# A change to a kernel

A Trainium2 kernel in Tile for eight cores. Each change is traced through the code before it is run; then its result is given, and at the end why.

## The inputs

From the reference program:

~~~python
D_MODEL = 1024
BATCH = 1
SEQ = 1024
DEPTH = 1
CHUNK = 64
N_META = 16
Q_BLOCK = 128
SB_HEADS = 8
SB_HEAD_DIM = 64
SB_WIDTH = SB_HEADS * SB_HEAD_DIM
SB_SCALE = SB_HEAD_DIM ** -0.5
HG_HEADS = 4
HG_KEY_DIM = 128
HG_VAL_DIM = 128
HG_KEY_WIDTH = HG_HEADS * HG_KEY_DIM
HG_VAL_WIDTH = HG_HEADS * HG_VAL_DIM
HG_SCALE = HG_KEY_DIM ** -0.5
N_BRANCH = 2
SPLIT_SIZES = (SB_WIDTH, SB_WIDTH, SB_WIDTH, SB_WIDTH,
               HG_KEY_WIDTH, HG_KEY_WIDTH, HG_VAL_WIDTH, HG_VAL_WIDTH,
               D_MODEL, D_MODEL)
IN_COLS = sum(SPLIT_SIZES)
EPS = 1e-6
kernel_name = "hybrid_stickbreak_hgrn2_block"
_drawn_inputs = setup_float32
def setup_float32(seed: int = 0) -> dict:
    key = jax.random.key(0)
    ks = jax.random.split(key, 10)
    f32 = jnp.float32
    x = jax.random.normal(ks[0], (BATCH, SEQ, D_MODEL), f32)
    meta = jax.random.normal(ks[1], (N_META, D_MODEL), f32)
    norm_g = 1.0 + 0.02 * jax.random.normal(ks[2], (DEPTH, D_MODEL), f32)
    w_in = jax.random.normal(ks[3], (DEPTH, D_MODEL, IN_COLS), f32) * D_MODEL ** -0.5
    w_sb_out = jax.random.normal(ks[4], (DEPTH, SB_WIDTH, D_MODEL), f32) * SB_WIDTH ** -0.5
    w_hg_out = jax.random.normal(ks[5], (DEPTH, HG_VAL_WIDTH, D_MODEL), f32) * HG_VAL_WIDTH ** -0.5
    w_out = jax.random.normal(ks[6], (DEPTH, D_MODEL, D_MODEL), f32) * D_MODEL ** -0.5
    hg_norm_g = 1.0 + 0.02 * jax.random.normal(ks[7], (DEPTH, HG_VAL_WIDTH), f32)
    hg_lb_logits = 0.1 * jax.random.normal(ks[8], (DEPTH + 1, HG_KEY_WIDTH), f32)
    final_norm_g = 1.0 + 0.02 * jax.random.normal(ks[9], (D_MODEL,), f32)
    return {"x": x, "meta": meta, "norm_g": norm_g, "w_in": w_in, "w_sb_out": w_sb_out,
            "w_hg_out": w_hg_out, "w_out": w_out, "hg_norm_g": hg_norm_g,
            "hg_lb_logits": hg_lb_logits, "final_norm_g": final_norm_g}
def setup_float32(seed=0):
    import zlib
    import numpy as np
    out = dict(_drawn_inputs(seed))
    spreads = {}
    factors = {'meta': 4.542,
     'norm_g': 5.076,
     'hg_norm_g': 8.0,
     'hg_lb_logits': 8.0,
     'final_norm_g': 2.851}
    for name, (base, spread) in spreads.items():
        noise = np.random.default_rng([zlib.crc32(name.encode()), seed]).standard_normal(out[name].shape)
        drawn = base * np.exp(spread * noise) if base else spread * noise
        out[name] = __import__('jax').numpy.asarray(drawn.astype(out[name].dtype))
    for name, factor in factors.items():
        out[name] = (out[name] * factor).astype(out[name].dtype)
    return out
def setup_inputs():
    return {k: jnp.asarray(v).astype(jnp.bfloat16) for k, v in setup_float32(0).items()}
~~~

## The kernel

This version passes the check below.

~~~python
from contextlib import ExitStack
import ml_dtypes
import numpy as np
import concourse.bass as bass
import concourse.tile as tile
from concourse import mybir
from concourse.replica_groups import get_cc_xor_peer_info
F32 = mybir.dt.float32
BF = mybir.dt.bfloat16
I32 = mybir.dt.int32
AF = mybir.ActivationFunctionType
OP = mybir.AluOpType
GROUPS = [list(range(8))]
EPS = 1e-6
NEG = -30000.0
LEVELS = (1, 2, 4, 8, 16)
def input_shard_spec():
    return {
        "x": (None, "hbm", None),
        "hg_norm_g": (None, ("core_a", "core_b")),
        "hg_lb_logits": (None, ("core_a", "core_b")),
    }
def _const_block():
    p = np.arange(128)[:, None]
    c = np.arange(128)[None, :]
    ident = (p == c).astype(np.float32)
    negtri = -(p > c).astype(np.float32)
    negones = -np.ones((128, 128), np.float32)
    maskneg = np.where(p >= c, NEG, 0.0).astype(np.float32)
    q = p % 32
    t = np.arange(32)[None, :]
    ms = [(q == t)]
    for B in LEVELS:
        ms.append((q // (2 * B) == t // (2 * B)) & (q % (2 * B) < B) & (t % (2 * B) >= B))
    return np.concatenate([ident, -ident, negtri, negones, maskneg] + [m.astype(np.float32) for m in ms], axis=1)
def kernel(tc: tile.TileContext, ins: dict, outs: list) -> None:
    nc = tc.nc
    x, meta, w_in = ins["x"], ins["meta"], ins["w_in"]
    out = outs[0]
    consts_d = nc.inline_tensor(_const_block().astype(ml_dtypes.bfloat16), name="cblk")
    fl_np = np.zeros((8, 2), np.float32)
    fl_np[0::2, 0] = 1.0
    fl_np[1::2, 1] = 1.0
    flags_d = nc.inline_tensor(fl_np, name="cflags")
    with ExitStack() as es:
        es.enter_context(tc.manual_schedule(engines={mybir.EngineType.SP, mybir.EngineType.Activation, mybir.EngineType.PE, mybir.EngineType.DVE, mybir.EngineType.Pool}))
        cp = es.enter_context(tc.sbuf_pool(name="cp", bufs=1))
        wp = es.enter_context(tc.sbuf_pool(name="wp", bufs=1))
        big = es.enter_context(tc.sbuf_pool(name="big", bufs=1))
        xp = es.enter_context(tc.sbuf_pool(name="xp", bufs=3))
        sm = es.enter_context(tc.sbuf_pool(name="sm", bufs=4))
        wk = es.enter_context(tc.sbuf_pool(name="wk", bufs=3))
        pp = es.enter_context(tc.psum_pool(name="pp", bufs=1))
        def mm_tile(name):
            return pp.tile([128, 512], F32, name=name, tag="mm", bufs=4)
        uAB = big.tile([128, 16, 512], BF, name="uAB", tag="u16")
        uA, uB = uAB[:, 0:8, :], uAB[:, 8:16, :]
        pair = es.enter_context(ExitStack())
        srecv = big.tile([128, 8, 128], BF, name="srecv")
        xown = big.tile([128, 2, 512], BF, name="xown")
        cx = pair.enter_context(tc.collective(replica_groups=GROUPS, shared_outs=[uB, srecv[:], xown[:]], sems=3))
        xsem, ssem, rsem = cx.sems
        cst = cp.tile([128, 640 + 192], BF, name="cst")
        ident = cst[:, 0:128]
        negident = cst[:, 128:256]
        negtri = cst[:, 256:384]
        negones = cst[:, 384:512]
        maskneg = cst[:, 512:640]
        def load_cols(dst, start, n):
            nc.sync.dma_start(out=dst, in_=w_in[0, :, bass.ds(start, n)].rearrange("(k p) c -> p k c", p=128))
        xt = [None] * 9
        def load_x(i):
            t = xp.tile([128, 1024], BF, name="xt", tag="xt", bufs=10)
            if i == 4:
                nc.sync.dma_start(out=t[0:16, :], in_=meta[:, :])
            else:
                nc.sync.dma_start(out=t[:], in_=x[0, 128 * i:128 * i + 128, :])
            xt[i] = t
        wf = wp.tile([128, 8, 128], BF, name="wf", tag="wf")
        wq = wp.tile([128, 8, 128], BF, name="wq", tag="wq")
        wig = wp.tile([128, 8, 256], BF, name="wig", tag="wig")
        wqk = wp.tile([128, 8, 128], BF, name="wqk", tag="wqk")
        wgv = wp.tile([128, 8, 128], BF, name="wgv", tag="wgv")
        g8 = cp.tile([8, 128], BF, name="g8")
        nc.scalar.dma_start(out=g8[:], in_=ins["norm_g"][0, :].rearrange("(k p) -> k p", p=128))
        nc.scalar.preload_act_table_set("natural_log_exp_and_others")
        pid_a = nc.scalar.partition_id()
        half_a = pid_a % 2
        load_x(0)
        load_x(1)
        nc.sync.dma_start(out=cst[:], in_=consts_d[:, :])
        load_x(2)
        load_x(3)
        load_x(4)
        pid = nc.sync.partition_id()
        hg, half = pid // 2, pid % 2
        load_cols(wq[:], hg * 128 + 2048, 128)
        load_cols(wf[:], hg * 128 + 2560, 128)
        lbl = cp.tile([128, 2], BF, name="lbl")
        nc.sync.dma_start(out=lbl[:], in_=ins["hg_lb_logits"].rearrange("a k -> k a"))
        gv = cp.tile([128, 128], BF, name="gv")
        nc.sync.dma_start(out=gv[:], in_=ins["hg_norm_g"][0:1, :].broadcast_to([128, 128]))
        load_cols(wig[:, :, 0:128], hg * 128 + 3072, 128)
        load_cols(wig[:, :, 128:256], hg * 128 + 3584, 128)
        load_cols(wqk[:, :, 0:64], pid * 64, 64)
        load_cols(wqk[:, :, 64:128], pid * 64 + 512, 64)
        load_cols(wgv[:, :, 0:64], pid * 64 + 1536, 64)
        load_cols(wgv[:, :, 64:128], pid * 64 + 1024, 64)
        flg = cp.tile([128, 2], F32, name="flg")
        nc.sync.dma_start(out=flg[:], in_=flags_d[bass.ds(pid, 1), :].broadcast_to([128, 2]))
        wgs = []
        def load_gate(k):
            nc.sync.dma_start(out=wgs[k][:], in_=w_in[0, :, 4096 + 512 * k:4608 + 512 * k].rearrange("(k p) c -> p k c", p=128))
        for k in range(4):
            wgs.append(wp.tile([128, 8, 512], BF, name="wg", tag="wg", bufs=4))
        wso = wp.tile([128, 4, 1024], BF, name="wso")
        who = wp.tile([128, 4, 1024], BF, name="who")
        warm = wk.tile([128, 512], BF, name="warm", tag="W", bufs=4)
        nc.vector.memset(warm[:], 0.0)
        mhalf = cp.tile([128, 4], F32, name="mhalf")
        nc.gpsimd.memset(mhalf[:], -0.5)
        epst = cp.tile([128, 1], F32, name="epst")
        nc.vector.memset(epst[:], EPS)
        Sf = big.tile([128, 528], F32, name="Sf")
        nc.vector.memset(Sf[:], 1.0)
        AT = big.tile([128, 4, 128], BF, name="AT")
        nc.vector.memset(AT[:], 0.0)
        qT = big.tile([128, 1040], BF, name="qT")
        kT = big.tile([128, 1040], BF, name="kT")
        vn = big.tile([128, 9, 128], BF, name="vn")
        for t in (qT, kT):
            nc.vector.memset(t[64:128, :].bitcast(F32), 0.0)
        nc.gpsimd.memset(vn[:].bitcast(F32), 0.0)
        qb = {}
        kb = {}
        for B in (0,) + LEVELS + (32, 64):
            qb[B] = big.tile([128, 512], BF, name=f"qb{B}", tag=f"qb{B}")
            kb[B] = big.tile([128, 512], BF, name=f"kb{B}", tag=f"kb{B}")
        quadf = cp.tile([128, 32], F32, name="quadf")
        lbd = cp.tile([128, 1], F32, name="lbd")
        uM = big.tile([128, 8, 16], BF, name="uM")
        rows = [128, 128, 128, 128, 16]
        xst, ptt = {}, {}
        ssb = sm.tile([128, 9], F32, name="ssb", tag="ssb", bufs=1)
        lnb = sm.tile([128, 9], F32, name="lnb", tag="lnb", bufs=1)
        rsb = sm.tile([128, 9], F32, name="rsb", tag="rsb", bufs=1)
        nc.vector.memset(ssb[:, 4:5], 1.0)
        def sumsq(i):
            n = rows[i]
            if i == 1:
                junk = wk.tile([128, 1024], BF, name="junkv", tag="tmp", bufs=3)
                nc.vector.scalar_tensor_tensor(out=junk[0:n, :], in0=xt[i][0:n, :], scalar=1.0 / 1024, in1=xt[i][0:n, :], op0=OP.mult, op1=OP.mult, accum_out=ssb[0:n, i:i + 1])
            else:
                junk = wk.tile([128, 1024], BF, name="junk", tag="junk", bufs=1)
                nc.scalar.activation(out=junk[0:n, :], in_=xt[i][0:n, :], func=AF.Square, scale=1.0 / 32, accum_out=ssb[0:n, i:i + 1])
        def rstd(a, b):
            nc.scalar.activation(out=lnb[:, a:b], in_=ssb[:, a:b], func=AF.Ln, bias=epst[:])
            nc.scalar.activation(out=rsb[:, a:b], in_=lnb[:, a:b], func=AF.Exp, scale=-0.5)
        def scale(i):
            n = rows[i]
            xst[i] = xp.tile([128, 1024], BF, name="xs", tag="xs", bufs=3)
            nc.vector.tensor_scalar(out=xst[i][0:n, :], in0=xt[i][0:n, :], scalar1=rsb[0:n, i:i + 1], scalar2=None, op0=OP.mult)
        def transp(i):
            n = rows[i]
            ptt[i] = pp.tile([128, 8, 128], BF, name="ptr", tag="ptr", bufs=2)
            for k in range(8):
                nc.tensor.transpose(ptt[i][:, k, 0:n], xst[i][0:n, 128 * k:128 * k + 128], ident[0:n, 0:n])
        def evac(i):
            n = rows[i]
            if i == 4:
                dst = uM[:]
            else:
                dst = uA[:, :, 128 * i:128 * i + 128]
            nc.vector.tensor_tensor(out=dst, in0=ptt[i][:, :, 0:n], in1=gfull[:, :, 0:n], op=OP.mult)
        pw = mm_tile("pw")
        def warm_up(k):
            for _ in range(k):
                nc.tensor.matmul(pw[:], warm[:, 0:128], warm[:], start=True, stop=True)
        warm_up(9)
        def proj(ps, w, u, n):
            for k in range(8):
                nc.tensor.matmul(ps, w[:, k, :], u[:, k, 0:n], start=(k == 0), stop=(k == 7))
        pid_v = nc.vector.partition_id()
        half_v = pid_v % 2
        psq = mm_tile("psq")
        psf = mm_tile("psf")
        def tile_proj(ps, w, i):
            for k in range(8):
                nc.tensor.matmul(ps[:, 128 * i:128 * i + 128], w[:, k, :], uA[:, k, 128 * i:128 * i + 128], start=(k == 0), stop=(k == 7))
        sumsq(0)
        rstd(0, 1)
        sumsq(1)
        rstd(1, 2)
        sumsq(2)
        rstd(2, 3)
        sumsq(3)
        rstd(3, 4)
        sumsq(4)
        rstd(4, 5)
        gT = pp.tile([128, 8, 128], BF, name="gT", tag="hg", bufs=1)
        nc.tensor.transpose(gT[:, 0, 0:8], g8[:], ident[0:8, 0:8])
        warm_up(2)
        gTs = cp.tile([128, 8], BF, name="gTs")
        nc.vector.tensor_copy(out=gTs[:], in_=gT[:, 0, 0:8])
        gfull = cp.tile([128, 8, 128], BF, name="gfull")
        nc.gpsimd.tensor_copy(out=gfull[:], in_=gTs[:].unsqueeze(2).broadcast_to([128, 8, 128]))
        for B in LEVELS:
            nc.gpsimd.memset(qb[B][:], 0.0)
            nc.gpsimd.memset(kb[B][:], 0.0)
        nc.gpsimd.tensor_tensor(out=lbd[:], in0=lbl[:, 0:1], in1=lbl[:, 1:2], op=OP.subtract)
        scale(0)
        transp(0)
        warm_up(2)
        scale(1)
        transp(1)
        warm_up(1)
        evac(0)
        tile_proj(psq, wq, 0)
        scale(2)
        transp(2)
        evac(1)
        tile_proj(psq, wq, 1)
        tile_proj(psf, wf, 0)
        scale(3)
        transp(3)
        evac(2)
        evac(3)
        scale(4)
        tile_proj(psf, wf, 1)
        tile_proj(psq, wq, 2)
        tile_proj(psf, wf, 2)
        tile_proj(psq, wq, 3)
        transp(4)
        evac(4)
        tile_proj(psf, wf, 3)
        thl = cp.tile([128, 1], F32, name="thl")
        nc.scalar.activation(out=thl[:], in_=lbd[:], func=AF.Tanh, scale=0.5)
        c0 = cp.tile([128, 1], F32, name="c0")
        nc.vector.tensor_scalar(out=c0[:], in0=thl[:], scalar1=0.25, scalar2=0.75, op0=OP.mult, op1=OP.add)
        c1 = cp.tile([128, 1], F32, name="c1")
        nc.vector.tensor_scalar(out=c1[:], in0=thl[:], scalar1=-0.25, scalar2=0.25, op0=OP.mult, op1=OP.add)
        nc1 = cp.tile([128, 1], F32, name="nc1")
        nc.vector.tensor_scalar(out=nc1[:], in0=thl[:], scalar1=0.25, scalar2=-0.25, op0=OP.mult, op1=OP.add)
        for arm in tc.SwitchCoreId([mybir.EngineType.Pool], n=128):
            to = get_cc_xor_peer_info(arm.logical, 1, node_id_4=arm.node_id_4)
            peer = arm.logical % 8 ^ 1
            ps = slice(64 * (peer % 2), 64 * (peer % 2) + 64)
            for h in range(2):
                cx.remote_dma(xown[64 * h:64 * h + 64, 1 - peer % 2, :], xt[peer // 2][ps, 512 * h:512 * h + 512], remote_sem=rsem, pid=to.peer_pid, routing_id=to.peer_routing_id, dma_engine_mask=to.peer_dma_mask)
            cx.remote_dma(uB, uA, remote_sem=xsem, pid=to.peer_pid, routing_id=to.peer_routing_id, dma_engine_mask=to.peer_dma_mask)
        gvs = cp.tile([128, 128], BF, name="gvs")
        nc.gpsimd.tensor_scalar(out=gvs[:], in0=gv[:], scalar1=0.5 ** 3 * 128.0 ** -0.5, scalar2=None, op0=OP.mult)
        def pair_done():
            cx.wait_inc(rsem, 32, acquire=[xown[:]])
            cx.wait_inc(xsem, 16, acquire=[uB])
        sig = big.tile([128, 528], F32, name="sig", tag="sig")
        qf = big.tile([128, 512], F32, name="qf")
        sq = wk.tile([128, 512], F32, name="sq", tag="tmp", bufs=3)
        nc.scalar.activation(out=sq[:], in_=psq[:], func=AF.Tanh, scale=0.5)
        nc.vector.scalar_tensor_tensor(out=qf[:], in0=sq[:], scalar=1.0, in1=psq[:], op0=OP.add, op1=OP.mult)
        for k in range(4):
            nc.vector.tensor_copy(out=wgs[k][:, 0, 0:1], in_=qf[:, 0:1])
            load_gate(k)
        psm = mm_tile("psm")
        proj(psm[:, 0:16], wf, uM, 16)
        nc.scalar.activation(out=sig[:, 16:528], in_=psf[:], func=AF.Tanh, scale=0.5)
        nc.scalar.activation(out=sig[:, 0:16], in_=psm[:, 0:16], func=AF.Tanh, scale=0.5)
        f = big.tile([128, 528], F32, name="f")
        kk = big.tile([128, 528], F32, name="kk")
        nc.scalar.activation(out=kk[:], in_=sig[:], func=AF.Identity, scale=nc1[:], bias=c1[:])
        nc.vector.tensor_scalar(out=f[:], in0=sig[:], scalar1=c1[:], scalar2=c0[:], op0=OP.mult, op1=OP.add)
        nc.gpsimd.tensor_scalar(out=kk[:, 0:16], in0=kk[:, 0:16], scalar1=flg[:, 0:1], scalar2=None, op0=OP.mult)
        def level(B):
            a = 0 if B <= 8 else 16
            na = (528 - a) // (2 * B)
            def v(t, off):
                return t[:, off:].rearrange("p (n h b) -> p n h b", h=2, b=B)
            nc.gpsimd.tensor_tensor(out=v(qb[B], 0)[:, :, 1, :], in0=v(qf, 0)[:, :, 1, :], in1=v(f, 16)[:, :, 1, :], op=OP.mult)
            if B == 1:
                nc.vector.tensor_copy(out=v(kb[B], 0)[:, :, 0, :], in_=v(kk, 16)[:, :, 0, :])
            else:
                nc.vector.tensor_tensor(out=v(kb[B], 0)[:, :, 0, :], in0=v(kk, 16)[:, :, 0, :], in1=v(Sf, 16)[:, :, 0, :], op=OP.mult)
            Sv, Pv = v(Sf, a), v(f, a)
            sh = [128, na, B]
            if B == 1:
                nc.vector.tensor_copy(out=Sv[:, :, 0, :], in_=Pv[:, :, 1, :])
            else:
                nc.vector.tensor_tensor(out=Sv[:, :, 0, :], in0=Sv[:, :, 0, :], in1=Pv[:, :, 1, B - 1:B].broadcast_to(sh), op=OP.mult)
            nc.vector.tensor_tensor(out=Pv[:, :, 1, :], in0=Pv[:, :, 1, :], in1=Pv[:, :, 0, B - 1:B].broadcast_to(sh), op=OP.mult)
        inat = big.tile([128, 5, 128], BF, name="inat")
        gn = big.tile([128, 4, 128], BF, name="gn")
        sgvs = []
        def ig_pair(c2):
            ps = mm_tile("psi")
            for c in range(2):
                o = 256 * c2 + 128 * c
                for k in range(8):
                    nc.tensor.matmul(ps[:, 256 * c:256 * c + 256], uA[:, k, o:o + 128], wig[:, k, :], start=(k == 0), stop=(k == 7))
            pv = ps[:].rearrange("p (c w v) -> p c w v", c=2, w=2)
            sgg = wk.tile([128, 256], F32, name="sgg", tag="sgg", bufs=2)
            sgv = sgg[:].rearrange("p (c v) -> p c v", c=2)
            nc.scalar.activation(out=sgv, in_=pv[:, :, 1, :], func=AF.Tanh, scale=0.5)
            nc.scalar.activation(out=inat[:, 1 + 2 * c2:3 + 2 * c2, :], in_=pv[:, :, 0, :], func=AF.Copy)
            sgvs.append((sgv, pv))
        def ig_gate(c2):
            sgv, pv = sgvs[c2]
            nc.vector.scalar_tensor_tensor(out=sgv, in0=sgv, scalar=1.0, in1=pv[:, :, 1, :], op0=OP.add, op1=OP.mult)
        def ig_gn(c2):
            nc.gpsimd.tensor_tensor(out=gn[:, 2 * c2:2 * c2 + 2, :], in0=sgvs[c2][0], in1=gvs[:].unsqueeze(1).broadcast_to([128, 2, 128]), op=OP.mult)
        level(1)
        level(2)
        uO = big.tile([128, 8, 128], BF, name="uO")
        ig_pair(0)
        ig_gate(0)
        level(4)
        ig_pair(1)
        psm = mm_tile("psm")
        proj(psm[:, 0:16], wig[:, :, 0:128], uM, 16)
        imT = big.tile([128, 16], BF, name="imT")
        nc.scalar.activation(out=imT[:], in_=psm[:, 0:16], func=AF.Copy)
        pair_done()
        ig_gate(1)
        level(8)
        nc.vector.tensor_copy(out=uO[:, :, bass.ds(half_v * 64, 64)], in_=uA[:, :, bass.ds(pid_v * 64, 64)])
        nc.vector.tensor_copy(out=uO[:, :, bass.ds(64 - half_v * 64, 64)], in_=uB[:, :, bass.ds(pid_v * 64, 64)])
        level(16)
        vT = big.tile([64, 1040], BF, name="vT", tag="vT")
        sgT = big.tile([64, 1040], BF, name="sgT")
        sgd = {}
        def sb_qk(u, fa):
            ps = mm_tile("ps")
            proj(ps[:], wqk, u, 512)
            nc.scalar.activation(out=qT[0:64, bass.ds(fa * 512 + 16, 512)], in_=ps[0:64, :], func=AF.Copy, scale=0.125)
            nc.scalar.activation(out=kT[0:64, bass.ds(fa * 512 + 16, 512)], in_=ps[64:128, :], func=AF.Copy)
        def sb_gv_late(u, fa):
            ps = mm_tile("ps")
            for k in range(8):
                nc.tensor.matmul(ps[:], wgv[:, k, :], u[:, k, :], start=(k == 0), stop=(k == 7))
            raw = big.tile([64, 512], BF, name="raw")
            th = big.tile([64, 512], BF, name="th", tag="kk")
            nc.vector.tensor_copy(out=raw[:], in_=ps[0:64, :])
            def values():
                nc.scalar.activation(out=vT[:, bass.ds(fa * 512 + 16, 512)], in_=ps[64:128, :], func=AF.Copy, scale=0.25)
            def tanh():
                nc.scalar.activation(out=th[:], in_=raw[:], func=AF.Tanh, scale=0.5)
            def gate(fv):
                nc.vector.scalar_tensor_tensor(out=sgT[:, bass.ds(fv * 512 + 16, 512)], in0=th[:], scalar=1.0, in1=raw[:], op0=OP.add, op1=OP.mult)
            return values, tanh, gate
        def sb_gv(u, fa, fv):
            ps = mm_tile("ps")
            for k in range(8):
                nc.tensor.matmul(ps[:], wgv[:, k, :], u[:, k, :], start=(k == 0), stop=(k == 7))
            sgm = wk.tile([64, 512], F32, name="sgm", tag="tmp", bufs=3)
            nc.scalar.activation(out=sgm[:], in_=ps[0:64, :], func=AF.Tanh, scale=0.5)
            nc.scalar.activation(out=vT[:, bass.ds(fa * 512 + 16, 512)], in_=ps[64:128, :], func=AF.Copy, scale=0.25)
            return lambda: nc.vector.scalar_tensor_tensor(out=sgT[:, bass.ds(fv * 512 + 16, 512)], in0=sgm[:], scalar=1.0, in1=ps[0:64, :], op0=OP.add, op1=OP.mult)
        sb_qk(uA, half_a)
        nc.gpsimd.tensor_copy(out=qb[0][:], in_=qf[:])
        level(32)
        fin = sb_gv(uA, half_a, half_v)
        psm = mm_tile("psm")
        proj(psm[:, 0:16], wqk, uM, 16)
        proj(psm[:, 16:32], wgv, uM, 16)
        nc.scalar.activation(out=kT[0:64, 0:16], in_=psm[64:128, 0:16], func=AF.Copy)
        nc.scalar.activation(out=vT[:, 0:16], in_=psm[64:128, 16:32], func=AF.Copy, scale=0.25)
        nc.scalar.preload_act_table_set("softplus")
        nc.gpsimd.tensor_copy(out=kb[0][:], in_=kk[:, 16:528])
        level(64)
        kS = big.tile([128, 528], BF, name="kS")
        nc.vector.tensor_tensor(out=kS[:], in0=kk[:], in1=Sf[:], op=OP.mult)
        Pf = f
        fin()
        qP = big.tile([128, 512], BF, name="qP")
        nc.gpsimd.tensor_tensor(out=qP[:], in0=qf[:], in1=Pf[:, 16:528], op=OP.mult)
        ig_gn(0)
        ig_gn(1)
        sb_qk(uB, 1 - half_a)
        def hg_tile(name):
            return pp.tile([128, 512], F32, name=name, tag="hg", bufs=1)
        sgate = big.tile([128, 16, 128], BF, name="sgate")
        gate_ps = {}
        def gate_mm(c4, lo=0, hi=4, tag="ptr"):
            if lo == 0:
                gate_ps[c4] = pp.tile([128, 512], F32, name="gps", tag=tag, bufs=2 if tag == "ptr" else 4)
            for c in range(lo, hi):
                for k in range(8):
                    nc.tensor.matmul(gate_ps[c4][:, 128 * c:128 * c + 128], wgs[c4][:, k, 128 * c:128 * c + 128], uO[:, k, :], start=(k == 0), stop=(k == 7))
        sg2 = big.tile([128, 8, 128], BF, name="sg2")
        def gate_plus(lo, hi):
            nc.gpsimd.tensor_scalar(out=sg2[:, lo:hi, :], in0=sgate[:, 8 + lo:8 + hi, :], scalar1=1.0, scalar2=None, op0=OP.add)
        def gate_act(c4):
            nc.scalar.activation(out=sgate[:, 4 * c4:4 * c4 + 4, :], in_=gate_ps[c4][:].rearrange("p (c t) -> p c t", t=128), func=AF.Tanh, scale=0.5)
        LS = {}
        AC = {}
        slots = []
        spare = [(big, "vT"), (big, "sig"), (wp, "wf"), (wp, "wqk"), (wp, "wgv"), (wp, "wig"), (xp, "xs"), (xp, "xs"), (xp, "xs")]
        def half_slot():
            if not slots:
                if spare:
                    pool, tag = spare.pop()
                    pair = pool.tile([128, 1024], BF, name="S" + tag, tag=tag, bufs=3 if tag == "xs" else 1)
                else:
                    pair = xp.tile([128, 1024], BF, name="S", tag="xt", bufs=10)
                slots.extend([pair[:, 512:1024], pair[:, 0:512]])
            return slots.pop()
        Zp = {}
        def scores(g, j):
            t0 = max(16 + 512 * g, 128 * j)
            t1 = 528 + 512 * g
            n = 128 if j < 8 else 16
            ps = mm_tile("pz")
            d1 = min(t1, 128 * j + 128)
            diag = d1 > t0
            nc.tensor.matmul(ps[0:n, 0:t1 - t0], kT[:, 128 * j:128 * j + n], qT[:, t0:t1], start=True, stop=not diag)
            if diag:
                nc.tensor.matmul(ps[0:n, 0:d1 - t0], ident[0:n, 0:n], maskneg[0:n, t0 - 128 * j:d1 - 128 * j], start=False, stop=True)
            Zp[g, j] = (ps, diag, t0, t1 - t0, n)
        def soft(g, j):
            ps, diag, t0, w, n = Zp[g, j]
            S, L = half_slot(), half_slot()
            nc.scalar.activation(out=S[0:n, 0:w], in_=ps[0:n, 0:w], func=AF.Softplus)
            nc.scalar.activation(out=L[0:n, 0:w], in_=ps[0:n, 0:w], func=AF.Softplus, scale=-1.0)
            LS[g, j] = (S, L, t0, w, n)
        def accum(g, j):
            S1_, _, u0, uw, un = LS[g, j + 1]
            if (g, j + 1) in AC:
                a = half_slot()
                pa_, pu0, puw = AC[g, j + 1]
                if pu0 > u0:
                    nc.vector.tensor_copy(out=a[:, 0:pu0 - u0], in_=S1_[:, 0:pu0 - u0])
                nc.vector.tensor_tensor(out=a[:, pu0 - u0:uw], in0=S1_[:, pu0 - u0:uw], in1=pa_[:, 0:puw], op=OP.add)
                AC[g, j] = (a, u0, uw)
            elif un < 128:
                a = xp.tile([128, 16], BF, name=f"ac{g}_{j}", tag=f"ac{g}_{j}", bufs=1)
                nc.vector.memset(a[:], 0.0)
                nc.vector.tensor_copy(out=a[0:un, 0:uw], in_=S1_[0:un, 0:uw])
                AC[g, j] = (a, u0, uw)
            else:
                AC[g, j] = (S1_, u0, uw)
        kSn = big.tile([128, 5, 128], BF, name="kSn")
        ptk = pp.tile([128, 8, 128], BF, name="ptb", tag="hg", bufs=1)
        late_values, late_tanh, late_gate = sb_gv_late(uB, 1 - half_a)
        scores(1, 3)
        soft(1, 3)
        late_values()
        for c in range(-1, 4):
            lo, n = (0, 16) if c < 0 else (16 + 128 * c, 128)
            nc.tensor.transpose(ptk[0:n, 1 + c, :], kS[:, lo:lo + n], ident)
        nc.tensor.transpose(ptk[0:16, 5, :], imT[:], ident)
        nc.vector.tensor_copy(out=inat[0:16, 0, :], in_=ptk[0:16, 5, :])
        nc.vector.tensor_copy(out=kSn[0:16, 0, :], in_=ptk[0:16, 0, :])
        nc.vector.tensor_copy(out=kSn[:, 1:5, :], in_=ptk[:, 1:5, :])
        scores(1, 2)
        soft(1, 2)
        gate_mm(0, 0, 2)
        pS = hg_tile("pS")
        nc.tensor.matmul(pS[:, 0:128], kSn[0:16, 0, :], inat[0:16, 0, :], start=True, stop=True)
        pD = pp.tile([128, 512], F32, name="pD", tag="pav", bufs=1)
        for c in range(4):
            nc.tensor.matmul(pD[:, 128 * c:128 * c + 128], kSn[:, 1 + c, :], inat[:, 1 + c, :], start=True, stop=True)
        scores(1, 1)
        soft(1, 1)
        gate_mm(0, 2, 4)
        scores(1, 0)
        soft(1, 0)
        S1 = big.tile([128, 128], F32, name="S1")
        send = big.tile([128, 128], BF, name="send")
        nc.vector.tensor_copy(out=S1[:], in_=pS[:, 0:128])
        cur = S1
        for c in range(4):
            last = 16 + 128 * c + 127
            nx = send if c == 3 else wk.tile([128, 128], F32, name="Sl", tag="Sl", bufs=2)
            nc.vector.scalar_tensor_tensor(out=nx[:], in0=cur[:], scalar=Pf[:, last:last + 1], in1=pD[:, 128 * c:128 * c + 128], op0=OP.mult, op1=OP.add)
            cur = nx
        inc = cx.remote_dma_broadcast_einops(srecv[:], send[:], remote_sem=ssem, repeat="R p f -> S p R f")
        D = big.tile([128, 512], F32, name="D")
        nc.vector.tensor_copy(out=D[:], in_=pD[:])
        wo = wp.tile([128, 8, 1024], BF, name="wo")
        for t in (who, wso, wo):
            nc.vector.tensor_copy(out=t[:, 0, 0:1], in_=D[:, 0:1])
        nc.sync.dma_start(out=who[:], in_=ins["w_hg_out"][0].rearrange("(r p) c -> p r c", p=128))
        nc.sync.dma_start(out=wso[:], in_=ins["w_sb_out"][0].rearrange("(r p) c -> p r c", p=128))
        nc.sync.dma_start(out=wo[:], in_=ins["w_out"][0].rearrange("(r p) c -> p r c", p=128))
        for h in range(2):
            hs, cs = slice(64 * h, 64 * h + 64), slice(512 * h, 512 * h + 512)
            nc.sync.dma_start(out=xown[hs, bass.ds(half, 1), :], in_=x[0, bass.ds(pid * 64, 64), cs].unsqueeze(1))
        gfin = cp.tile([128, 256], BF, name="gfin")
        for q in range(4):
            nc.sync.dma_start(out=gfin[32 * q:32 * q + 32, :], in_=ins["final_norm_g"][256 * q:256 * q + 256].unsqueeze(0).broadcast_to([32, 256]))
        a2 = None
        def intra(b0, lv):
            nonlocal a2
            pa = hg_tile("pa") if b0 == 0 else pp.tile([128, 512], F32, name="pa2", tag="pav", bufs=1)
            for bi, B in enumerate(lv):
                for c in range(4):
                    for j in range(4):
                        o = 128 * c + 32 * j
                        nc.tensor.matmul(pa[32 * j:32 * j + 32, 128 * bi + 32 * c:128 * bi + 32 * c + 32], kb[B][:, o:o + 32], qb[B][:, o:o + 32], start=True, stop=True, tile_position=(0, 32 * j))
            nl = len(lv)
            am = wk.tile([128, 4, 4, 32], F32, name="am", tag="tmp", bufs=3)
            mk = cst[:, 640 + 32 * b0:640 + 32 * (b0 + nl)].rearrange("p (l t) -> p l t", t=32).unsqueeze(2).broadcast_to([128, nl, 4, 32])
            nc.vector.tensor_tensor(out=am[:, 0:nl, :, :], in0=pa[:, 0:128 * nl].rearrange("p (l c t) -> p l c t", l=nl, t=32), in1=mk, op=OP.mult)
            if b0 == 0:
                a2 = wk.tile([128, 2, 4, 32], F32, name="a2", tag="sgg", bufs=2)
                nc.gpsimd.tensor_tensor(out=a2[:], in0=am[:, 0:2, :, :], in1=am[:, 2:4, :, :], op=OP.add)
            else:
                nc.gpsimd.tensor_tensor(out=a2[:], in0=a2[:], in1=am[:, 0:2, :, :], op=OP.add)
        def intra_fin():
            for j in range(4):
                sl = slice(32 * j, 32 * j + 32)
                nc.gpsimd.tensor_tensor(out=AT[sl, :, sl], in0=a2[sl, 0, :, :], in1=a2[sl, 1, :, :], op=OP.add)
        def intra_big():
            pa = hg_tile("pa")
            for c in range(4):
                for j in (0, 2):
                    o = 128 * c + 32 * j
                    nc.tensor.matmul(pa[32 * j:32 * j + 32, 32 * c:32 * c + 32], kb[32][:, o:o + 32], qb[32][:, o + 32:o + 64], start=True, stop=True, tile_position=(0, 32 * j))
            for c in range(4):
                o = 128 * c
                nc.tensor.matmul(pa[0:64, 128 + 64 * c:192 + 64 * c], kb[64][:, o:o + 64], qb[64][:, o + 64:o + 128], start=True, stop=True)
            def copy32(j):
                nc.vector.tensor_copy(out=AT[32 * j:32 * j + 32, :, 32 * j + 32:32 * j + 64], in_=pa[32 * j:32 * j + 32, 0:128].rearrange("p (c t) -> p c t", t=32))
            def copy64():
                nc.vector.tensor_copy(out=AT[0:64, :, 64:128], in_=pa[0:64, 128:384].rearrange("p (c t) -> p c t", t=64))
            return [lambda: copy32(0), lambda: copy32(2), copy64]
        cx.wait_inc(ssem, inc, acquire=[srecv[:]])
        pair.close()
        scores(1, 8)
        intra(0, (0, 1, 2, 4))
        soft(1, 8)
        intra(4, (8, 16))
        intra_fin()
        def score(g, j):
            scores(g, j)
            soft(g, j)
        Sc = []
        def hg_state(fill):
            cur = big.tile([128, 128], F32, name="Sin")
            nc.vector.scalar_tensor_tensor(out=cur[:].unsqueeze(1), in0=srecv[:, bass.ds(pid_v // 2 * 2, 1), :], scalar=flg[:, 1:2], in1=S1[:].unsqueeze(1), op0=OP.mult, op1=OP.add)
            for c in range(4):
                if fill:
                    fill.pop(0)()
                nx = None
                if c < 3:
                    last = 16 + 128 * c + 127
                    nx = wk.tile([128, 128], F32, name="Sl2", tag="Sl2", bufs=2)
                    nc.vector.scalar_tensor_tensor(out=nx[:], in0=cur[:], scalar=Pf[:, last:last + 1], in1=D[:, 128 * c:128 * c + 128], op0=OP.mult, op1=OP.add)
                sb_ = wk.tile([128, 128], BF, name="Sb", tag="Sb", bufs=4)
                nc.vector.tensor_copy(out=sb_[:], in_=cur[:])
                Sc.append(sb_)
                cur = nx
        def hg_out_mm():
            po = hg_tile("po")
            for c in range(4):
                nc.tensor.matmul(po[:, 128 * c:128 * c + 128], AT[:, c, :], inat[:, 1 + c, :], start=True, stop=False)
                nc.tensor.matmul(po[:, 128 * c:128 * c + 128], qP[:, 128 * c:128 * c + 128], Sc[c][:], start=False, stop=True)
            return po
        half2 = cp.tile([128, 64], F32, name="half2")
        nc.gpsimd.tensor_tensor(out=half2[:], in0=ident[:, 0:64], in1=ident[:, 64:128], op=OP.add)
        nc.gpsimd.tensor_tensor(out=quadf[:], in0=half2[:, 0:32], in1=half2[:, 32:64], op=OP.add)
        yhT = big.tile([128, 512], BF, name="yhT", tag="kb1")
        yh = big.tile([128, 4, 128], BF, name="yh", tag="qb1")
        hss = sm.tile([128, 4], F32, name="hss", tag="hss", bufs=1)
        def hg_square(po):
            for c in range(4):
                junk = wk.tile([128, 1024], BF, name="junk", tag="junk", bufs=1)
                nc.scalar.activation(out=junk[:, 0:128], in_=po[:, 128 * c:128 * c + 128], func=AF.Square, scale=0.5 / 128.0, accum_out=hss[:, c:c + 1])
        hsd = sm.tile([128, 4], F32, name="hsd", tag="hsd", bufs=1)
        def hg_rstd():
            nc.gpsimd.tensor_scalar(out=hsd[:], in0=hss[:], scalar1=EPS, scalar2=None, op0=OP.add)
            nc.gpsimd.tensor_tensor(out=hsd[:], in0=hsd[:], in1=mhalf[:], op=OP.pow)
        def hg_scale(po):
            for c in range(4):
                nc.vector.scalar_tensor_tensor(out=yh[:, c, :], in0=po[:, 128 * c:128 * c + 128], scalar=hsd[:, c:c + 1], in1=gn[:, c, :], op0=OP.mult, op1=OP.mult)
        def hg_transpose():
            ptr = pp.tile([128, 8, 128], BF, name="ptb", tag="hg", bufs=1)
            for c in range(4):
                nc.tensor.transpose(ptr[:, c, :], yh[:, c, :], ident)
            nc.vector.tensor_copy(out=yhT[:], in_=ptr[:, 0:4, :].rearrange("p c t -> p (c t)"))
        score(1, 7)
        score(1, 6)
        score(1, 5)
        hg_state(intra_big())
        ptv = pp.tile([128, 9, 64], BF, name="ptv", tag="pav", bufs=1)
        for j in range(9):
            n = 128 if j < 8 else 16
            nc.tensor.transpose(ptv[0:n, j, :], vT[:, 128 * j:128 * j + n], ident[0:64, 0:64])
        gate_mm(1, 0, 1)
        score(1, 4)
        nc.vector.tensor_copy(out=vn[:, 0:8, 0:64], in_=ptv[:, 0:8, :])
        nc.vector.tensor_copy(out=vn[0:16, 8, 0:64], in_=ptv[0:16, 8, :])
        for j in (7, 6, 5, 4, 3):
            accum(1, j)
        gate_mm(1, 1, 2)
        score(0, 4)
        accum(1, 2)
        score(0, 3)
        accum(1, 1)
        score(0, 2)
        accum(1, 0)
        gate_mm(1, 2, 3)
        score(0, 1)
        po = hg_out_mm()
        score(0, 0)
        gate_mm(1, 3, 4)
        every = big.tile([128, 8, 4, 256], BF, name="every", tag="u16")
        ysT = wp.tile([64, 2, 8, 64], BF, name="ysT", tag="wq")
        yhr = big.tile([128, 8, 64], BF, name="yhr")
        ysr = big.tile([64, 2, 8, 64], BF, name="ysr")
        ys2 = big.tile([128, 2, 4, 64], BF, name="ys2")
        tail = es.enter_context(ExitStack())
        cc = tail.enter_context(tc.collective(replica_groups=GROUPS, shared_outs=[yhr[:], ysr[:], every[:, 1:8, :, :]], sems=7))
        sem_h, sem_s1, sem_s0, *sem_out = cc.sems
        Wt = {}
        def weights(g, j):
            S, L, t0, w, n = LS[g, j]
            pe = mm_tile("pe")
            more = (g, j) in AC
            nc.tensor.matmul(pe[0:n, 0:w], negtri[0:n, 0:n], S[0:n, 0:w], start=True, stop=not more)
            if more:
                a, u0, uw = AC[g, j]
                nc.tensor.matmul(pe[0:n, u0 - t0:w], negones[:, 0:n], a[:, 0:uw], start=False, stop=True)
            Wt[g, j] = wk.tile([128, 512], BF, name="W", tag="W", bufs=4)
            ex = wk.tile([128, 512], F32, name="ex", tag="tmp", bufs=3)
            nc.vector.tensor_tensor(out=ex[0:n, 0:w], in0=pe[0:n, 0:w], in1=L[0:n, 0:w], op=OP.subtract)
            nc.scalar.activation(out=Wt[g, j][0:n, 0:w], in_=ex[0:n, 0:w], func=AF.Exp)
        seq = [(1, j) for j in (4, 3, 2, 1, 0, 5, 6, 7, 8)] + [(0, j) for j in range(5)]
        pavs = {1: pp.tile([128, 512], F32, name="pav", tag="pav", bufs=1)}
        def av(i):
            g, j = seq[i]
            S, L, t0, w, n = LS[g, j]
            first = i == 0 or seq[i - 1][0] != g
            last = i + 1 == len(seq) or seq[i + 1][0] != g
            g0 = 16 + 512 * g
            if first and g == 0:
                pavs[0] = mm_tile("pav0")
            nc.tensor.matmul(pavs[g][:, t0 - g0:512], vn[0:n, j, :], Wt[g, j][0:n, 0:w], start=first, stop=last)
        def y_s(g):
            nc.vector.tensor_tensor(out=ysT[:, g, :, :], in0=pavs[g][0:64, :].rearrange("p (s t) -> p s t", t=64), in1=sgT[:, 16 + 512 * g:528 + 512 * g].rearrange("p (s t) -> p s t", t=64), op=OP.mult)
            sem = sem_s1 if g else sem_s0
            inc = cc.remote_dma_broadcast_einops(ysr[:, g, :, :], ysT[:, g, :, :], remote_sem=sem, rearrange="R p S t -> S p R t")
            cc.wait_inc(sem, inc, acquire=[ysr[:, g, :, :]])
        t2s = []
        def project_h(c2):
            p2 = pp.tile([128, 512], F32, name="p2", tag="ptr", bufs=2)
            for c in range(4):
                ct = 4 * c2 + c
                for r in range(4):
                    nc.tensor.matmul(p2[:, 128 * c:128 * c + 128], who[:, r, 128 * ct:128 * ct + 128], yhr[:, 2 * r:2 * r + 2, :], start=(r == 0), stop=(r == 3))
            t2 = wk.tile([128, 4, 128], BF, name="t2", tag="t2", bufs=2)
            nc.scalar.activation(out=t2[:], in_=p2[:].rearrange("p (c t) -> p c t", t=128), func=AF.Copy)
            t2s.append(t2)
        def gate_h(c2, g):
            ts = slice(64 * g, 64 * g + 64)
            nc.gpsimd.tensor_tensor(out=t2s[c2][:, :, ts], in0=t2s[c2][:, :, ts], in1=sg2[:, 4 * c2:4 * c2 + 4, ts], op=OP.mult)
        mT = wp.tile([128, 8, 128], BF, name="mT", tag="wqk")
        pfs, t1s, p1s = {}, {}, {}
        def residual(s):
            g = s // 2
            tag = "pav" if s == 0 else "ptr"
            pfs[s] = pp.tile([128, 512], F32, name="pf", tag=tag, bufs=1 if s == 0 else 2)
            for q in range(4):
                i0 = 64 * (q // 2) + 32 * (s % 2)
                nc.tensor.matmul(pfs[s][32 * q:32 * q + 32, 0:256], ident[:, i0:i0 + 32], xown[:, g, 256 * (q % 2):256 * (q % 2) + 256], start=True, stop=False, tile_position=(0, 32 * q))
        def heads_to_rows(g):
            ysv = ysr[:, g, :, :].rearrange("p (r two) t -> p r two t", two=2)
            nc.vector.tensor_copy(out=ys2[0:64, g, :, :], in_=ysv[:, :, 0, :])
            nc.vector.tensor_copy(out=ys2[64:128, g, :, :], in_=ysv[:, :, 1, :])
        def s_mm(g, c2):
            p1 = p1s[g, c2] = mm_tile("p1")
            for c in range(4):
                ct = 4 * c2 + c
                for r in range(4):
                    nc.tensor.matmul(p1[:, 64 * c:64 * c + 64], wso[:, r, 128 * ct:128 * ct + 128], ys2[:, g, r, :], start=(r == 0), stop=(r == 3))
        def gate_merge(g, c2):
            ts = slice(64 * g, 64 * g + 64)
            t1 = wk.tile([128, 4, 64], BF, name="t1", tag="t1", bufs=2)
            p1 = p1s[g, c2][:, 0:256].rearrange("p (c t) -> p c t", t=64)
            for h in (0, 2):
                nc.vector.scalar_tensor_tensor(out=t1[:, h:h + 2, :], in0=sgate[:, 4 * c2 + h:4 * c2 + h + 2, ts], scalar=1.0, in1=p1[:, h:h + 2, :], op0=OP.add, op1=OP.mult)
            for h in (0, 2):
                nc.vector.tensor_tensor(out=mT[:, 4 * c2 + h:4 * c2 + h + 2, ts], in0=t1[:, h:h + 2, :], in1=t2s[c2][:, h:h + 2, ts], op=OP.add)
        def project_o(s, lo, hi):
            for ct in range(lo, hi):
                for q in range(4):
                    nc.tensor.matmul(pfs[s][32 * q:32 * q + 32, 0:256], mT[:, ct, 32 * s:32 * s + 32], wo[:, ct, 256 * q:256 * q + 256], start=False, stop=(ct == 7), tile_position=(0, 32 * q))
        fss = sm.tile([128, 4], F32, name="fss", tag="fss", bufs=1)
        fln = sm.tile([128, 4], F32, name="fln", tag="fln", bufs=1)
        fsd = sm.tile([128, 4], F32, name="fsd", tag="fsd", bufs=1)
        hf = wp.tile([128, 4, 256], F32, name="hf", tag="wig")
        def final_square(s):
            junk = wk.tile([128, 1024], BF, name="junk", tag="junk", bufs=1)
            nc.scalar.activation(out=junk[:, 0:256], in_=pfs[s][:, 0:256], func=AF.Square, scale=1.0 / 32, accum_out=fss[:, s:s + 1])
        def final_gain(s):
            nc.vector.tensor_tensor(out=hf[:, s, :], in0=pfs[s][:, 0:256], in1=gfin[:], op=OP.mult)
        def final_rstd(s):
            pn = hg_tile("pn")
            for q in range(4):
                nc.tensor.matmul(pn[32 * q:32 * q + 32, 0:1], quadf[:], fss[:, s:s + 1], start=True, stop=True, tile_position=(0, 32 * q))
            nc.scalar.activation(out=fln[:, s:s + 1], in_=pn[:, 0:1], func=AF.Ln, bias=epst[:])
            nc.scalar.activation(out=fsd[:, s:s + 1], in_=fln[:, s:s + 1], func=AF.Exp, scale=-0.5)
        def final_scale(s, both=True):
            if not both:
                nc.vector.tensor_scalar(out=every[:, 0, s, :], in0=hf[:, s, :], scalar1=fsd[:, s:s + 1], scalar2=None, op0=OP.mult)
                return
            nc.vector.tensor_scalar(out=every[:, 0, s, 0:128], in0=hf[:, s, 0:128], scalar1=fsd[:, s:s + 1], scalar2=None, op0=OP.mult)
            nc.scalar.activation(out=every[:, 0, s, 128:256], in_=hf[:, s, 128:256], func=AF.Copy, scale=fsd[:, s:s + 1])
        def y_h():
            inc = cc.remote_dma_broadcast_einops(yhr[:], yhT[:].rearrange("p (s t) -> p s t", s=8), remote_sem=sem_h, rearrange="R p S t -> S p R t")
            cc.wait_inc(sem_h, inc, acquire=[yhr[:]])
        def W(i):
            weights(*seq[i])
        W(0)
        W(1)
        W(2)
        hg_square(po)
        gate_mm(2, 0, 2, tag="mm")
        W(3)
        hg_rstd()
        av(0)
        W(4)
        for j in (3, 2, 1, 0):
            accum(0, j)
        gate_act(0)
        late_tanh()
        av(1)
        gate_mm(2, 2, 4)
        av(2)
        W(5)
        W(6)
        gate_act(1)
        av(3)
        gate_mm(3, 0, 1)
        W(7)
        W(8)
        hg_scale(po)
        late_gate(1 - half_v)
        av(4)
        gate_act(2)
        gate_mm(3, 1, 2)
        av(5)
        W(9)
        hg_transpose()
        gate_plus(0, 2)
        y_h()
        av(6)
        av(7)
        av(8)
        gate_plus(2, 4)
        W(10)
        y_s(1)
        gate_mm(3, 2, 4)
        gate_act(3)
        gate_plus(4, 8)
        av(9)
        W(11)
        W(12)
        W(13)
        project_h(0)
        av(10)
        av(11)
        av(12)
        av(13)
        y_s(0)
        heads_to_rows(1)
        gate_h(0, 1)
        project_h(1)
        gate_h(1, 1)
        nc.scalar.preload_act_table_set("natural_log_exp_and_others")
        s_mm(1, 0)
        gate_merge(1, 0)
        s_mm(1, 1)
        gate_merge(1, 1)
        gate_h(0, 0)
        gate_h(1, 0)
        residual(2)
        residual(3)
        project_o(2, 0, 8)
        heads_to_rows(0)
        final_square(2)
        final_gain(2)
        project_o(3, 0, 5)
        final_rstd(2)
        project_o(3, 5, 8)
        final_gain(3)
        final_scale(2)
        final_square(3)
        s_mm(0, 0)
        gate_merge(0, 0)
        s_mm(0, 1)
        gate_merge(0, 1)
        residual(0)
        residual(1)
        final_rstd(3)
        final_scale(3)
        project_o(0, 0, 8)
        final_square(0)
        final_gain(0)
        project_o(1, 0, 4)
        final_rstd(0)
        project_o(1, 4, 8)
        final_square(1)
        final_scale(0, both=False)
        final_gain(1)
        final_rstd(1)
        final_scale(1)
        order = (2, 3, 0, 1)
        for arm in tc.SwitchCoreId([mybir.EngineType.Pool], n=128):
            rank = arm.logical % 8
            if rank == 0:
                cc.wait_entry_barrier(synchronizes=[every[:, 1:8, :, :]])
            for sem, s in zip(sem_out, order):
                if rank == 0:
                    total = sum(get_cc_xor_peer_info(arm.logical + q, q, node_id_4=arm.node_id_4).peer_dma_mask.bit_count() for q in range(1, 8))
                    cc.wait_inc(sem, total, acquire=[every[:, 1:8, s, :]])
                else:
                    to = get_cc_xor_peer_info(arm.logical, rank, node_id_4=arm.node_id_4)
                    cc.remote_dma(every[:, rank, s, :], every[:, 0, s, :], remote_sem=sem, pid=to.peer_pid, routing_id=to.peer_routing_id, dma_engine_mask=to.peer_dma_mask)
        tail.close()
        rows = out[0].rearrange("(g r a t) c -> g a t r c", g=2, a=2, t=32)
        with tc.If(pid == 0):
            for s in order:
                for q in range(4):
                    nc.sync.dma_start(out=rows[s // 2, s % 2, :, :, 256 * q:256 * q + 256], in_=every[32 * q:32 * q + 32, :, s, :])
~~~

## The check

Each version is built for the chip and then run in the instruction-level simulator with its race detector on. The run must end, and the outputs must be finite and agree with the reference within bounds. A version can fail by a data race, a semaphore race, a deadlock, NaN or inf, wrong values, a read of memory that it has not written, or a refusal by the build. The simulator fills memory that was never written with NaN and refuses most reads of bytes that still belong to an earlier tile. Tile gives a tile its slot at its first write; tiles of one tag take their slots in the order in which the code first writes them, while other ready work may be reordered; a deadlock over slots is found when the kernel is built.

## Change 1, to the kernel above

~~~diff
--- before.py
+++ after.py
@@ -390,6 +390,8 @@
             nc.gpsimd.tensor_scalar(out=sg2[:, lo:hi, :], in0=sgate[:, 8 + lo:8 + hi, :], scalar1=1.0, scalar2=None, op0=OP.add)
         def gate_act(c4):
             nc.scalar.activation(out=sgate[:, 4 * c4:4 * c4 + 4, :], in_=gate_ps[c4][:].rearrange("p (c t) -> p c t", t=128), func=AF.Tanh, scale=0.5)
+        keep = cp.tile([128, 128], BF, name="keep")
+        nc.gpsimd.tensor_scalar(out=keep[:], in0=maskneg, scalar1=-0.5, scalar2=None, op0=OP.is_ge)
         LS = {}
         AC = {}
         slots = []
@@ -410,7 +412,7 @@
             n = 128 if j < 8 else 16
             ps = mm_tile("pz")
             d1 = min(t1, 128 * j + 128)
-            diag = d1 > t0
+            diag = d1 > t0 and g == 1
             nc.tensor.matmul(ps[0:n, 0:t1 - t0], kT[:, 128 * j:128 * j + n], qT[:, t0:t1], start=True, stop=not diag)
             if diag:
                 nc.tensor.matmul(ps[0:n, 0:d1 - t0], ident[0:n, 0:n], maskneg[0:n, t0 - 128 * j:d1 - 128 * j], start=False, stop=True)
@@ -421,6 +423,11 @@
             nc.scalar.activation(out=S[0:n, 0:w], in_=ps[0:n, 0:w], func=AF.Softplus)
             nc.scalar.activation(out=L[0:n, 0:w], in_=ps[0:n, 0:w], func=AF.Softplus, scale=-1.0)
             LS[g, j] = (S, L, t0, w, n)
+            d = 128 * j + 128 - t0
+            if g == 0 and d > 0:
+                d, m0 = min(d, w), t0 - 128 * j
+                nc.gpsimd.tensor_tensor(out=S[0:n, 0:d], in0=S[0:n, 0:d], in1=keep[0:n, m0:m0 + d], op=OP.mult)
+                nc.gpsimd.tensor_tensor(out=L[0:n, 0:d], in0=L[0:n, 0:d], in1=maskneg[0:n, m0:m0 + d], op=OP.subtract)
         def accum(g, j):
             S1_, _, u0, uw, un = LS[g, j + 1]
             if (g, j + 1) in AC:
@@ -443,6 +450,8 @@
         scores(1, 3)
         soft(1, 3)
         late_values()
+        scores(1, 2)
+        soft(1, 2)
         for c in range(-1, 4):
             lo, n = (0, 16) if c < 0 else (16 + 128 * c, 128)
             nc.tensor.transpose(ptk[0:n, 1 + c, :], kS[:, lo:lo + n], ident)
@@ -450,8 +459,6 @@
         nc.vector.tensor_copy(out=inat[0:16, 0, :], in_=ptk[0:16, 5, :])
         nc.vector.tensor_copy(out=kSn[0:16, 0, :], in_=ptk[0:16, 0, :])
         nc.vector.tensor_copy(out=kSn[:, 1:5, :], in_=ptk[:, 1:5, :])
-        scores(1, 2)
-        soft(1, 2)
         gate_mm(0, 0, 2)
         pS = hg_tile("pS")
         nc.tensor.matmul(pS[:, 0:128], kSn[0:16, 0, :], inat[0:16, 0, :], start=True, stop=True)
@@ -712,9 +719,9 @@
             weights(*seq[i])
         W(0)
         W(1)
-        W(2)
         hg_square(po)
         gate_mm(2, 0, 2, tag="mm")
+        W(2)
         W(3)
         hg_rstd()
         av(0)
~~~

### Trace

1. Hunks in order.
 (a) New `keep`, [128,128] BF in `cp` under its own tag (256 B per partition), written by Pool from `maskneg`.
 (b) `diag` in `scores` now needs `g == 1`. For g=0 the mask matmul goes and the first matmul gets `stop=True`.
 (c) `soft` gains two in-place Pool ops on S and L for g=0.
 (d) `scores(1, 2); soft(1, 2)` move before the `ptk` transposes (tags "mm", "hg", half slots).
 (e) `W(2)` moves after `hg_square(po)` and `gate_mm(2, 0, 2, tag="mm")`.

2. Is `keep` legal and right? `maskneg` is `cst[:, 512:640]`, loaded by the early SP DMA and already an AP. It holds 0 or about -30000. `is_ge -0.5` gives 1.0 where p < c and 0.0 where p >= c. Both operands are in SBUF, so the rule in the Trainium skill's PSUM page that GpSimd cannot touch PSUM is kept. The Trainium skill does not list Pool's compare ops; the kernel already runs `pow`, `mult` and `add` there. Small residual doubt.

3. Is there space for 256 B more? The sum is in bytes per partition, rounded to 32.
 - cp: 5696 + 256 = 5952.
 - wp: 12288 (wf, wq, wig, wqk, wgv) + 32768 (wg) + 16384 (wso, who) + 16384 (wo) = 77824.
 - big: 16384 for u16, 16384 for sixteen qb/kb tiles, 48832 for the rest = 81600.
 - xp: 20480 + 6144 + 32 (`ac1_7`) = 26656.
 - sm: 352.
 - wk: 4096 + 6144 + 2048 + 2048 + 1024 + 1024 + 1024 + 2048 + 1024 = 20480.
 The total is 212864. The SBUF page leaves 224 - 16, about 208 KiB, or 212992. It fits by 128 B on this count. Any hidden builder reservation is not printed, so this stays the thinnest margin.

4. Do the mask columns agree? The old code added `maskneg[:, t0-128j : d1-128j]` to columns 0..d1-t0.
 - j=0: t0=16, w=512, d=112, m0=16, so columns 16:128; formerly d1=128, also 16:128.
 - j=2: t0=256, w=272, d=128, m0=0; formerly d1=384, 0:128.
 - j=4: t0=512, w=16, d=min(128,16)=16, m0=0; formerly d1=528, 0:16.
 All are equal, and n=128 throughout.

5. Are the values equal? Formerly, in masked places, S=softplus(z-30000)=0 and L≈30000-z. Now S·0=0 and L-(-30000)=L+30000. `weights` takes `pe - L` into Exp, giving 0 either way. In open places S·1 and L-0 are unchanged. Softplus now sees unmasked z on the triangle, of the same kind as the z it already handles elsewhere, so no inf for 0 to multiply into NaN is visible. The PSUM tile is fully written by one `start=True, stop=True` matmul over 0:w.

6. Who reads S and L, and when? `accum(0, 3)` aliases S of (0,4) as AC; `accum(0,2..0)` on DVE and `weights(0,j)` on PE and DVE come later in code than the Pool writes. Tile tracks ACT→Pool and Pool→DVE/PE dependencies on these bytes and emits the waits. The GPSIMD page warns that consecutive Pool instructions do not order different cores; here `keep`, S and L are read at the same partitions that each core wrote, and Tile adds waits regardless.

7. Can Pool block in a cycle? The new ops wait on ACT's softplus, which waits on PE's scores. Pool's earlier work (`intra_fin`, `quadf`) is already issued, so `hg_out_mm` is not stuck behind them. Later Pool work, such as `hg_rstd`, follows. No back edge.

8. Hunk (d): the "mm" order is late `ps`, pz(1,3), pz(1,2) both ways, as only "hg" tiles lie between. Half slots still pop xs, xs, xs, wig. On ACT, `late_values` still precedes `soft(1,2)`, and the DVE `raw` copy comes before. The `ptk` copies simply follow. Closed.

9. Hunk (e): "mm" first writes become pe0, pe1, gate2, pe2, pe3. gate2 is held until `gate_act(2)`, after W(8). Would pe5 or pe6 need its slot? Slots come from a free pool, and pe0..pe2 free at each DVE subtract, leaving three slots cycling. W tag: W0..W3 fill four, W4 still follows `av(0)`. `av(2)` still follows W(2). `hg_square(po)` needs only `po`, already issued. No cycle.

10. Weighing: the mask rewrite is algebraically the same, and the moves keep slot order sound. The riskiest new access is Pool's in-place write of S before AC reads it, closed by `LS[g, j]` being filled and masked before `accum(0, j)`. The remaining risk is a refusal over the 128 B margin or the compare op. A pass is forecast.

Verdict before the run: it passes the check (chance of passing: 80 in 100).

### Result

The version was refused by the build.

~~~text
ValueError: Not enough space for pool "wk" with 20 kb per partition, max_allocated=0 in MemoryType.SB. There was 19.96875 kb per partition left
Pool allocated at kernel.py:62
~~~

## Trying a fix

The message gives pool `wk` a need of 20 KiB per partition, 20480 B, and says 19.96875 KiB, 20448 B, was left. The build lacks 32 B. The line `keep = cp.tile([128, 128], BF, name="keep")` set this off: it adds 256 B to `cp`, and without it 20704 B would be left. Step 3 got the need of `wk` right, but its 128 B of margin is 160 B too generous against the message. A repair has to supply at least 32 B without shrinking a live tile. `gv` in `cp` has the shape and dtype of `keep`, and its only reader is the Pool op that writes `gvs`, which comes before `keep` on the same engine. Sharing its slot makes `keep` cost nothing; taking space from the working pools would alter rotations.

~~~diff
--- before.py
+++ after.py
@@ -99,5 +99,5 @@
         lbl = cp.tile([128, 2], BF, name="lbl")
         nc.sync.dma_start(out=lbl[:], in_=ins["hg_lb_logits"].rearrange("a k -> k a"))
-        gv = cp.tile([128, 128], BF, name="gv")
+        gv = cp.tile([128, 128], BF, name="gv", tag="gv")
         nc.sync.dma_start(out=gv[:], in_=ins["hg_norm_g"][0:1, :].broadcast_to([128, 128]))
         load_cols(wig[:, :, 0:128], hg * 128 + 3072, 128)
@@ -391,5 +391,5 @@
         def gate_act(c4):
             nc.scalar.activation(out=sgate[:, 4 * c4:4 * c4 + 4, :], in_=gate_ps[c4][:].rearrange("p (c t) -> p c t", t=128), func=AF.Tanh, scale=0.5)
-        keep = cp.tile([128, 128], BF, name="keep")
+        keep = cp.tile([128, 128], BF, name="keep", tag="gv")
         nc.gpsimd.tensor_scalar(out=keep[:], in0=maskneg, scalar1=-0.5, scalar2=None, op0=OP.is_ge)
         LS = {}
~~~

Both tiles take 256 B in one slot, so the space total returns to that of the passing kernel and `wk` finds 20704 B. The new edge makes the first write of `keep` wait for the read of `gv` by the `gvs` op, earlier in Pool's own order, so no cycle over slots arises. What remains is what the refusal hid: the `is_ge` op on Pool, the in-place masking, the moved `scores(1, 2)` and `soft(1, 2)`, and the moved `W(2)`, all of which look sound. Chance of passing: 88 in 100.

The patched version passed the check.

The run confirms that the shortage is gone and that the hunks it hid, from `is_ge` on Pool to the moved `W(2)`, pass together; none was tested alone, and the patched version was not run on a chip. The patch cures the fault and gives up no part of the change. Its added wait follows Pool's own order. By the same count the slot of `gvs`, last read in `ig_gn(1)`, would also serve, though that was not run.

## Why change 1 failed

The deciding rule is that, without `offset=`, a tile under a new tag takes bytes of its own in its pool, while a tile under an existing tag of that pool, no larger than that tag's slot, adds none. The pool sizes come from the code, the exact space left from the message; the SBUF page of the Trainium skill gives about 208 KiB. Before the change, 224 B to spare protected these lines.

On a chip. The build refuses this version, so no program exists and nothing reaches a chip.

The trace in hindsight. Step 3 went wrong in its conclusion. Its pool sizes and its total of 212864 follow from the code; of these the message confirms only the 20480 for `wk`. False is "It fits by 128 B on this count": the page's rounded "about 208 KiB" was used as an exact limit of 212992, while the 20448 B in the message and the 192384 B counted for the other pools make 212832.

The step did say that "Any hidden builder reservation is not printed", and step 10 named "a refusal over the 128 B margin". Yet a pass was still forecast at 80.

The printed code showed that `keep` was the only growth, 256 B, and that the total came within 128 B of an approximate figure. That made refusal a real possibility; the missing 160 B themselves are visible only through the message.

Step 2's doubt over `is_ge` on Pool is answered for the build and the simulator: the patched version keeps the same op. It also keeps the masking and the moves of steps 4 to 9, and it passed.

To carry over. When a change gives a new tile its own tag in a nearly full SBUF, do not treat the nominal 208 KiB as exact: a margin of 128 B was smaller than the 160 B that the build held back here.
